# A change to a kernel

A Trainium2 kernel in raw Bass. Each change is traced through the code before it is run; then its result is given, and at the end why.

## The inputs

From the reference program:

~~~python
D_MODEL = 1024
BATCH = 1
SEQ = 256
DEPTH = 1
PLE_DIM = 256
MOBA_HEADS = 8
MOBA_HEAD_DIM = 64
MOBA_BLOCK = 256
MOBA_TOPK = 3
MOBA_Q_CHUNK = 32
ROPE_THETA = 500000.0
PARTIAL_ROT = MOBA_HEAD_DIM // 4
MOBA_W = MOBA_HEADS * MOBA_HEAD_DIM
MLA_HEADS = 8
MLA_Q_LORA = 512
MLA_KV_LORA = 256
MLA_NOPE = 64
MLA_ROPE = 32
MLA_V = 64
MLA_QK = MLA_NOPE + MLA_ROPE
MLA_ROPE_THETA = 10000.0
ATTN_Q_BLOCK = 128
PEER_HEADS = 8
PEER_N_KEYS = 128
PEER_N_EXPERTS = PEER_N_KEYS * PEER_N_KEYS
PEER_KEY_DIM = 256
PEER_TOPK = 16
PEER_TOKEN_CHUNK = 128
N_BRANCH = 2
IN_SPLITS = [MOBA_W, 2 * MOBA_W, 3 * MOBA_W, 3 * MOBA_W + MLA_Q_LORA,
             3 * MOBA_W + MLA_Q_LORA + MLA_KV_LORA,
             3 * MOBA_W + MLA_Q_LORA + MLA_KV_LORA + MLA_ROPE,
             3 * MOBA_W + MLA_Q_LORA + MLA_KV_LORA + MLA_ROPE + D_MODEL]
IN_COLS = 3 * MOBA_W + MLA_Q_LORA + MLA_KV_LORA + MLA_ROPE + N_BRANCH * D_MODEL
DEEPNORM_ALPHA = (2.0 * DEPTH) ** 0.25
NEG_INF = -1e30
def setup_inputs(seed: int = 0) -> dict:
    key = jax.random.key(seed)
    ks = jax.random.split(key, 24)
    f32 = jnp.float32
    L, D = DEPTH, D_MODEL
    def nrm(k, shape, scale):
        return jax.random.normal(k, shape, f32) * scale
    return {
        "x": nrm(ks[0], (BATCH, SEQ, D), 1.0),
        "p": nrm(ks[1], (DEPTH, BATCH, SEQ, PLE_DIM), 1.0),
        "w_in": nrm(ks[2], (L, D, IN_COLS), D ** -0.5),
        "b_gates": nrm(ks[3], (L, N_BRANCH, D), 0.02),
        "mla_q_norm": 1.0 + nrm(ks[4], (L, MLA_Q_LORA), 0.02),
        "w_q_up": nrm(ks[5], (L, MLA_Q_LORA, MLA_HEADS * MLA_QK), MLA_Q_LORA ** -0.5),
        "mla_kv_norm": 1.0 + nrm(ks[6], (L, MLA_KV_LORA), 0.02),
        "w_kv_up": nrm(ks[7], (L, MLA_KV_LORA, MLA_HEADS * (MLA_NOPE + MLA_V)), MLA_KV_LORA ** -0.5),
        "w_branch_moba": nrm(ks[8], (L, MOBA_W, D), MOBA_W ** -0.5),
        "w_branch_mla": nrm(ks[9], (L, MLA_HEADS * MLA_V, D), (MLA_HEADS * MLA_V) ** -0.5),
        "w_out": nrm(ks[10], (L, D, D), D ** -0.5 * DEEPNORM_BETA),
        "ln1_g": 1.0 + nrm(ks[11], (L, D), 0.02),
        "ln1_b": nrm(ks[12], (L, D), 0.02),
        "peer_w_q": nrm(ks[13], (L, D, PEER_HEADS * PEER_KEY_DIM), D ** -0.5),
        "peer_sub_keys": nrm(ks[14], (L, PEER_HEADS, 2, PEER_N_KEYS, PEER_KEY_DIM // 2), (PEER_KEY_DIM // 2) ** -0.5),
        "peer_u": nrm(ks[15], (L, PEER_N_EXPERTS, D), D ** -0.5),
        "peer_v": nrm(ks[16], (L, PEER_N_EXPERTS, D), DEEPNORM_BETA),
        "w_ple_proj": nrm(ks[17], (L, PLE_DIM, D), PLE_DIM ** -0.5 * DEEPNORM_BETA),
        "w_ple_gate": nrm(ks[18], (L, D, D), D ** -0.5),
        "b_ple_gate": nrm(ks[19], (L, D), 0.02),
        "ln2_g": 1.0 + nrm(ks[20], (L, D), 0.02),
        "ln2_b": nrm(ks[21], (L, D), 0.02),
    }
def setup_inputs(seed=0):
    import zlib
    import numpy as np
    out = dict(_drawn_inputs(seed))
    spreads = {}
    factors = {'b_gates': 8.0,
     'mla_q_norm': 7.383,
     'mla_kv_norm': 5.68,
     'b_ple_gate': 30.446,
     'ln2_g': 8.792,
     'ln2_b': 8.126}
    for name, (base, spread) in spreads.items():
        noise = np.random.default_rng([zlib.crc32(name.encode()), seed]).standard_normal(out[name].shape)
        drawn = base * np.exp(spread * noise) if base else spread * noise
        out[name] = __import__('jax').numpy.asarray(drawn.astype(out[name].dtype))
    for name, factor in factors.items():
        out[name] = (out[name] * factor).astype(out[name].dtype)
    return out
~~~

## The kernel

This version passes the check below. Parts that the changes do not touch are left out, as marked.

~~~python
from contextlib import ExitStack
import numpy as np
import concourse.bass as bass
from concourse import mybir
P = 128
D = 1024
T = 256
NT = T // P
KD = D // P
H = 8
DH = 64
ROT = DH // 4
QLORA, KVLORA, ROPE = 512, 256, 32
DQK = DH + ROPE
W = H * DH
Q0, K0, V0, CQ0, CKV0, KR0 = 0, W, 2 * W, 3 * W, 3 * W + QLORA, 3 * W + QLORA + KVLORA
TOK = KR0 + ROPE
IN_COLS = TOK + 2 * D
CHUNK = 256
PH = 8
NK = 128
DKH = 128
HP = 2 * PH
TK = 16
SLOTS = PH * TK
PLE = 256
OHT = 8
HEADS_AHEAD = 3
SIMS_AFTER = {3: 0, 8: 1, 12: 2}
BLOCKS = 4
FIRST = 4
SCORES_AHEAD = HEADS_AHEAD + 1
SLOTS_P = HEADS_AHEAD + 1
AHEAD = 24
AHEAD_LOW = 20
ALPHA = 2.0 ** 0.25
LN_EPS, RMS_EPS = 1e-5, 1e-6
NEG = -1e30
LOWEST = -3.0e38
# ... lines 40 to 43 left out
ALU = mybir.AluOpType
ACT = mybir.ActivationFunctionType
AX_X = mybir.AxisListType.X
C_ID, C_MASK, C_IOTA, C_ROPE = 0, P, P + T, 2 * P + T
ROPE_W = 2 * ROT + 2 * ROPE
C_COLS = C_ROPE + NT * ROPE_W
B_GATE, B_QN, B_KVN = 0, 2 * KD, 2 * KD + QLORA // P
B_COLS = B_KVN + KVLORA // P
KB = 1024
class Banks:
    def __init__(self, ctx, nc, psum, order):
        self.psum = psum
        self.full = [ctx.enter_context(nc.semaphore(f"bank_full{b}")) for b in range(8)]
        self.drained = [ctx.enter_context(nc.semaphore(f"bank_drained{b}")) for b in range(8)]
        self.order = order
        self.at = {name: g for g, name in enumerate(order)}
    def fill(self, pe, name):
        g = self.at[name]
        if g >= 8:
            pe.wait_ge(self.drained[g % 8], g // 8)
        return self.psum[g % 8]
    def filled(self, name, last):
        last.then_inc(self.full[self.at[name] % 8], 1)
    def read(self, eng, name):
        g = self.at[name]
        eng.wait_ge(self.full[g % 8], g // 8 + 1)
        return self.psum[g % 8]
    def drain(self, name, last):
        last.then_inc(self.drained[self.at[name] % 8], 1)
    def await_drained(self, eng, name):
        g = self.at[name]
        eng.wait_ge(self.drained[g % 8], g // 8 + 1)
class Steps:
    def __init__(self, ctx, nc, name):
        self.sem = ctx.enter_context(nc.semaphore(name))
        self.n = 0
    def done(self, ins):
        ins.then_inc(self.sem, 1)
        self.n += 1
    def wait(self, eng):
        eng.wait_ge(self.sem, self.n)
def over(eng, lo, hi, step, unroll=4):
    rounds = (hi - lo) // unroll
    if rounds:
        with eng.Fori(0, rounds) as i:
            for r in range(unroll):
                step(i * unroll + (lo + r), lo + r)
    for b in range(lo + rounds * unroll, hi):
        step(b, b)
# ... lines 93 to 120 left out
def memory(nc):
    m = {}
    base = -(-nc.sbuf_base // 32) * 32
    def put(name, shape, off, dt=F32):
        size = int(np.prod(shape[1:])) * (2 if dt == BF16 else 4)
        m[name] = nc.alloc_sbuf_tensor_at(name, shape, dt, offset=base + off)
        return off + -(-size // 32) * 32
# ... lines 128 to 166 left out
    assert base + o <= nc.sbuf_usable_end, o
    put("G", [P, NK, T], 0)
    o = put("subk", [P, HP, NK], 8 * KB)
    o = put("pqT", [P, HP, T], o)
    o = put("sims", [P, NT, HP, NK], o)
    o = put("sims2", [P, 4, NK], o)
    assert o <= 64 * KB, o
    o = put("b_hi", [P, 4, KD, P], 64 * KB, F32R)
    o = put("b_lo", [P, 4, KD, P], o, F32R)
    o = put("b_raw", [P, BLOCKS, KD, P], 112 * KB)
    assert o <= 128 * KB, o
    put("ahead", [P, AHEAD_LOW, T], 128 * KB)
    put("ahead_high", [P, AHEAD - AHEAD_LOW, T], 172 * KB)
    o = put("cand", [P, 2, TK * TK], 148 * KB)
    o = put("cand2", [P, 2, TK * TK], o)
# ... lines 182 to 193 left out
    o = put("pstat", [P, 2, NT, PH], o)
    o = put("oh1_plain", [P, 2, NK, OHT], 148 * KB, BF16)
    assert o == 152 * KB, o
    o = put("gateT", [P, T], o)
    o = put("keys", [P, 2, T], o, BF16)
    o = put("iota_t", [P, NK, OHT], o, BF16)
    o = put("oh1", [P, 2, OHT, NK], o)
    o = put("oh2", [P, 2, OHT, NK], o)
    assert o <= 172 * KB, o
    put("oh2_plain", [P, 2, NK, OHT], 192 * KB, BF16)
    o = put("u_raw", [P, 2, KD, P], 128 * KB)
    o = put("u_hi", [P, 2, KD, P], o, F32R)
# ... lines 206 to 215 left out
    assert o <= 196 * KB, o
    put("v_deep", [P, 2, D], 0)
    o = put("w_g_raw", [P, KD, D], 0)
    o = put("w_g_hi", [P, KD, D], o, F32R)
# ... lines 220 to 232 left out
def made_ahead(m, b):
    if isinstance(b, int) and b >= AHEAD_LOW:
        return m["ahead_high"][:, b - AHEAD_LOW, :]
    return m["ahead"][:, bass.ds(b, 1), :].rearrange("p o t -> p (o t)")
def rope(nc, dve, steps, src, dst, tmp, table, heads, rot, last):
    half = rot // 2
    cos = table[:, 0:rot].unsqueeze(1).to_broadcast([P, heads, rot])
    sin = table[:, rot:2 * rot].unsqueeze(1).to_broadcast([P, heads, rot])
    a, b = tmp
    steps.done(nc.vector.tensor_tensor(a, src, cos, ALU.mult))
    steps.done(nc.vector.tensor_tensor(b[:, :, 0:half], src[:, :, half:rot], sin[:, :, 0:half], ALU.mult))
    steps.done(nc.vector.tensor_tensor(b[:, :, half:rot], src[:, :, 0:half], sin[:, :, half:rot], ALU.mult))
    steps.wait(dve)
    last.done(nc.vector.tensor_tensor(dst, a, b, ALU.add))
    last.wait(dve)
def half_stats(nc, steps, st, z, c):
    steps.done(nc.vector.bn_stats(st[:, 6 * c:6 * c + 6], z[:, c * 512:(c + 1) * 512]))
# ... lines 250 to 264 left out
PAIRS = [(n, c) for n in range(NT) for c in range(2)]
HALVES = (slice(0, KD // 2), slice(KD // 2, KD))
QUP = ((0, 5 * DQK), (5 * DQK, H * DQK))
W_STARTS = list(range(0, KR0, CHUNK)) + list(range(TOK, IN_COLS, CHUNK))
W_WIDTHS = [CHUNK] * (KR0 // CHUNK - 1) + [CHUNK + ROPE] + [CHUNK] * (2 * D // CHUNK)
TOK_CHUNKS = KR0 // CHUNK
GPC = CHUNK // P
CQ_CHUNK = CQ0 // CHUNK
def front(nc, io, m, bank, block_in):
# ... lines 274 to 281 left out
    with ExitStack() as ctx:
        def sem(name):
            return ctx.enter_context(nc.semaphore(name))
# ... lines 285 to 310 left out
        def _(sp):
            xT = io["xT"].rearrange("(k p) t -> p k t", p=P)
            w_in = io["w_in"].rearrange("(k p) c -> p k c", p=P)
            for i, half in enumerate(HALVES):
                sp.dma_start(m["xT"][:, half], xT[:, half]).then_inc(x_in[i], 16)
                sp.dma_start(m["w_raw"][:, 0, half, 0:CHUNK], w_in[:, half, 0:CHUNK]).then_inc(w_first_in[i], 16)
            for c in range(n_chunks):
                if c == 2:
                    sp.wait_ge(w_first_ok, 2)
                if c > 2:
                    sp.wait_ge(w_ok, c - 2)
                a, w = W_STARTS[c], W_WIDTHS[c]
                if c:
                    sp.dma_start(m["w_raw"][:, c % 2, :, 0:w], w_in[:, :, a:a + w]).then_inc(w_in_sem[c % 2], 16)
                if c == 1:
                    sp.dma_start(m["consts"][:], io["consts"]).then_inc(c_in, 16)
                    sp.dma_start(m["cols"][:], io["cols"]).then_inc(b_in, 16)
                if 4 <= c < 4 + QLORA // P:
                    k = c - 4
                    sp.dma_start(m["w_q_up"][:, k, :], io["w_q_up"][k * P:(k + 1) * P, :]).then_inc(wq_in, 16)
                if 11 <= c < 11 + KVLORA // P:
                    k = c - 11
                    sp.dma_start(m["w_kv_up"][:, k, :], io["w_kv_up"][k * P:(k + 1) * P, :]).then_inc(wkv_in, 16)
            for b, w in enumerate(("w_branch_moba", "w_branch_mla")):
                sp.dma_start(m["w_br"][:, b], io[w].rearrange("(k p) c -> p k c", p=P)).then_inc(wb_in, 16)
            for j in (13, 15):
                bank.read(sp, ("gate", j))
            sp.dma_start(m["w_out"][:], io["w_out"].rearrange("(k p) c -> p k c", p=P)).then_inc(wo_in, 16)
            sp.dma_start(m["x_tok"][:], io["x"].rearrange("(n p) d -> p n d", p=P)).then_inc(xt_in, 16)
            sp.dma_start(m["ln1"][:, 0, :], io["ln1_g"].partition_broadcast(P)).then_inc(ln_in, 16)
            sp.dma_start(m["ln1"][:, 1, :], io["ln1_b"].partition_broadcast(P)).then_inc(ln_in, 16)
            bank.read(sp, ("br", KD - 1))
            for b in range(FIRST + BLOCKS):
                if b >= BLOCKS:
                    sp.wait_ge(b_first_ok, b - BLOCKS + 1)
                sp.dma_start(m["b_raw"][:, b % BLOCKS], io["peer_wqT"][b]).then_inc(block_in[b % BLOCKS], 16)
        @block.tensor
        def _(pe):
            def split_matmul(out, w, x, k, last):
                nc.tensor.matmul(out, w[0], x[0], start=(k == 0), stop=False)
                nc.tensor.matmul(out, w[0], x[1], start=False, stop=False)
                return nc.tensor.matmul(out, w[1], x[0], start=False, stop=last)
            def gate(j):
                c = TOK_CHUNKS + j // GPC
                if j % GPC == 0:
                    pe.wait_ge(w_ok, c)
                ps = bank.fill(pe, ("gate", j))
                cols = slice(j % GPC * P, (j % GPC + 1) * P)
                for k in range(KD):
                    last = split_matmul(ps[:, 0:T], [m[w][:, c % 2, k, cols] for w in ("wi_hi", "wi_lo")],
                                        [m[x][:, k, :] for x in ("x_hi", "x_lo")], k, k == KD - 1)
                bank.filled(("gate", j), last)
            def turn(name, blocks, width=P):
                ps = bank.fill(pe, name)
                for i, b in enumerate(blocks):
                    last = nc.tensor.transpose(ps[0:width, i * P:(i + 1) * P], b, ident)
                bank.filled(name, last)
# ... lines 368 to 409 left out
            KK = KVLORA // P
# ... lines 411 to 432 left out
            def operands(h):
                if h < H:
                    r = slice(DH * (h % 2), DH * (h % 2) + DH)
                    return m["qT"][r, h // 2, :], m["kT"][r, h // 2, :]
                return m["qmT"][0:DQK, h - H, :], m["kmT"][0:DQK, h - H, :]
# ... lines 438 to 453 left out
                bank.filled(("S", h), nc.tensor.matmul(ps[:, P:P + T], q[:, P:T], k[:, :], start=True, stop=True))
            def values(h):
                bank.await_drained(pe, ("PT", h))
                v = (lambda n: tok[:, n, V0 + h * DH:V0 + (h + 1) * DH]) if h < H else \
                    (lambda n: m["vm"][:, n, (h - H) * DH:(h - H + 1) * DH])
                pT = m["probsT"][:, h % HEADS_AHEAD]
                ps = bank.fill(pe, ("Y", h))
                nc.tensor.matmul(ps[0:DH, 0:P], v(0), pT[:, 0, :], start=True, stop=True)
                nc.tensor.matmul(ps[0:DH, P:T], v(0), pT[:, 1, :], start=True, stop=False)
                last = nc.tensor.matmul(ps[0:DH, P:T], v(1), pT[:, 2, :], start=False, stop=True)
                bank.filled(("Y", h), last)
# ... lines 465 to 475 left out
            for c in range(KD):
                pe.wait_ge(wb_ok, c + 1)
                ps = bank.fill(pe, ("br", c))
                for b in range(2):
                    K = W // P
# ... lines 481 to 499 left out
        def _(act):
            def copy_out(name, dst, src):
                bank.drain(name, nc.scalar.activation(dst, src(bank.read(act, name)), ACT.Copy))
            def w_hi(c):
                act.wait_ge(w_in_sem[c % 2], 16 * ((c + 1) // 2))
                if c >= 2:
                    used = c - 2
                    bank.read(act, ("tok", used, NT - 1) if used < TOK_CHUNKS
                              else ("gate", GPC * (used - TOK_CHUNKS) + GPC - 1))
                w = W_WIDTHS[c]
                nc.scalar.activation(m["wi_hi"][:, c % 2, :, 0:w], m["w_raw"][:, c % 2, :, 0:w],
                                     ACT.Copy).then_inc(w_hi_ok, 1)
# ... lines 512 to 517 left out
            for c in range(TOK_CHUNKS):
                a, w = W_STARTS[c], W_WIDTHS[c]
                for n in range(NT):
                    copy_out(("tok", c, n), tok[:, n, a:a + w], lambda ps: ps[:, 0:w])
                w_hi(c + 2)
            squares = m["scratch"]
# ... lines 524 to 535 left out
            def gate(j):
                ps = bank.read(act, ("gate", j))
                bank.drain(("gate", j), nc.scalar.activation(m["sigT"][:, j // KD, j % KD, :], ps[:, 0:T], ACT.Sigmoid,
                                                             bias=m["cols"][:, B_GATE + j:B_GATE + j + 1]))
                c = TOK_CHUNKS + j // GPC + 2
                if j % GPC == GPC - 1 and c < n_chunks:
                    w_hi(c)
            for j in range(8):
                gate(j)
            copy_out(("krT",), m["kmT"][DH:DQK, :, :], lambda ps: ps[0:ROPE, 0:T].unsqueeze(1).to_broadcast([ROPE, H, T]))
            for j in range(8, 12):
                gate(j)
# ... lines 548 to 550 left out
            for n in range(NT):
                for c, (a, b) in enumerate(QUP):
                    copy_out(("qup", n, c), m["qm"][:, n, a:b], lambda ps: ps[:, 0:b - a])
            for g in range(H // 2):
                copy_out(("knT", g), m["kmT"][0:DH, 2 * g:2 * g + 2, :],
                         lambda ps: ps[0:DH, :].rearrange("p (e t) -> p e t", e=2))
            for n in range(NT):
                copy_out(("vm", n), m["vm"][:, n, :], lambda ps: ps[:, 0:W])
            for j in range(12, 16):
                gate(j)
            for n in range(NT):
                for c in range(2):
                    copy_out(("qmT", n, c), m["qmT"][0:DQK, 4 * c:4 * c + 4, n * P:(n + 1) * P],
                             lambda ps: ps[0:DQK, :].rearrange("p (h t) -> p h t", h=4))
            def expo(h):
                act.wait_ge(nmax.sem, h + 1)
                for n in range(NT):
                    w = (n + 1) * P
                    pr = m["probs"][:, h % SLOTS_P, n, 0:w]
                    last = nc.scalar.activation(pr, pr, ACT.Exp, bias=nmx[:, 2 * h + n:2 * h + n + 1],
                                                accum_out=den[:, 2 * h + n:2 * h + n + 1])
                last.then_inc(exped, 1)
            def y_hi(h):
                ps = bank.read(act, ("Y", h))
                r = slice(DH * (h % 2), DH * (h % 2) + DH)
                nc.scalar.activation(m["yT_hi"][r, h // H, h % H // 2, :], ps[0:DH, 0:T], ACT.Copy).then_inc(y_hi_ok, 1)
            def wb_hi(c):
                if c == 0:
                    act.wait_ge(wb_in, 32)
                    bank.read(act, ("S", 2 * H - 1))
                if c >= 2:
                    bank.read(act, ("br", c - 2))
                nc.scalar.activation(m["wb_hi"][:, c % 2].rearrange("p (b k) e -> p b k e", b=2),
                                     m["w_br"][:, :, :, c * P:(c + 1) * P], ACT.Copy).then_inc(wb_hi_ok, 1)
            expo(0)
            expo(1)
            for h in range(2 * H):
# ... lines 588 to 593 left out
                if h >= HEADS_AHEAD:
                    bank.read(act, ("Y", h - HEADS_AHEAD))
                copy_out(("PT", h), m["probsT"][:, h % HEADS_AHEAD].rearrange("p a b -> p (a b)"), lambda ps: ps[:, 0:3 * P])
            y_hi(2 * H - 2)
            y_hi(2 * H - 1)
# ... lines 599 to 615 left out
            def table(n, rot):
                o = C_ROPE + n * ROPE_W + (0 if rot == ROT else 2 * ROT)
                return m["consts"][:, o:o + 2 * rot]
            def temps(heads, rot):
                return [x[:, 0:heads * rot].rearrange("p (h d) -> p h d", d=rot) for x in tmp]
            def w_lo(c):
                dve.wait_ge(w_hi_ok, c)
                w = W_WIDTHS[c]
                nc.vector.tensor_tensor(m["wi_lo"][:, c % 2, :, 0:w], m["w_raw"][:, c % 2, :, 0:w],
                                        m["wi_hi"][:, c % 2, :, 0:w].bitcast(F32), ALU.subtract).then_inc(w_ok, 1)
# ... lines 626 to 696 left out
            def normalise(h):
                dve.wait_ge(exped, h + 1)
                dv.done(nc.vector.reciprocal(rden[:, 2 * h:2 * h + 2], den[:, 2 * h:2 * h + 2]))
                dv.wait(dve)
                for n in range(NT):
                    pr = m["probs"][:, h % SLOTS_P, n, 0:(n + 1) * P]
                    last = nc.vector.tensor_scalar(pr, pr, rden[:, 2 * h + n:2 * h + n + 1], None, ALU.mult)
                probs_ok.done(last)
            def keep_y(h):
                ps = bank.read(dve, ("Y", h))
                r = slice(DH * (h % 2), DH * (h % 2) + DH)
                dve.wait_ge(y_hi_ok, h + 1)
                bank.drain(("Y", h), nc.vector.tensor_tensor(
                    m[f"yT_lo{h // H}"][r, h % H // 2, :], ps[0:DH, 0:T],
                    m["yT_hi"][r, h // H, h % H // 2, :].bitcast(F32), ALU.subtract))
            def wb_lo(c):
                dve.wait_ge(wb_hi_ok, c + 1)
                nc.vector.tensor_tensor(m["wb_lo"][:, c % 2].rearrange("p (b k) e -> p b k e", b=2),
                                        m["w_br"][:, :, :, c * P:(c + 1) * P],
                                        m["wb_hi"][:, c % 2].bitcast(F32).rearrange("p (b k) e -> p b k e", b=2),
                                        ALU.subtract).then_inc(wb_ok, 1)
# ... lines 718 to 765 left out
def split_product(nc, out, w_hi, w_lo, x_hi, x_lo):
    for k in range(KD):
        nc.tensor.matmul(out, w_hi[:, k, :], x_hi[:, k, :], start=(k == 0), stop=False)
        nc.tensor.matmul(out, w_hi[:, k, :], x_lo[:, k, :], start=False, stop=False)
        last = nc.tensor.matmul(out, w_lo[:, k, :], x_hi[:, k, :], start=False, stop=(k == KD - 1))
    return last
def route(nc, io, m, bank, b_in, v_in):
    consts = m["consts"]
    ident, iota = consts[:, C_ID:C_ID + P], consts[:, C_IOTA:C_IOTA + NK]
    iota16 = consts[:, C_IOTA:C_IOTA + TK]
    GT = 4
    RINGS = 2
    RAW, RING = BLOCKS, 4
    BODY = RINGS * OHT
    BANKS = BODY // GT
    with ExitStack() as ctx:
        def sem(name):
            return ctx.enter_context(nc.semaphore(name))
# ... lines 784 to 800 left out
        def _(sp):
            def load(src, base):
                def step(b, s):
                    sp.wait_ge(b_ok, b + base + 1)
                    sp.dma_start(m["b_raw"][:, s % RAW], src[bass.ds(b, 1)].rearrange("o p k e -> (o p) k e")
                                 ).then_inc(b_in[s % RAW], 16)
                return step
            sp.dma_start(m["subk"][:], io["subkT"].rearrange("h d n -> d h n")).then_inc(subk_in, 16)
            over(sp, FIRST + RAW, HP, load(io["peer_wqT"], 0))
            over(sp, 0, AHEAD, load(io["uT"], HP))
            sp.wait_ge(oh1_ok, T // OHT + RINGS)
            sp.dma_start(m["v_raw"][:, 0], io["v"][0]).then_inc(v_in[0], 16)
        @block.gpsimd
        def _(pool):
            def split_lo(b, s):
                pool.wait_ge(b_hi_ok, b + 1)
                pool.wait_ge(b_done, b + 1)
                nc.gpsimd.tensor_tensor(m["b_lo"][:, s % RING], m["b_raw"][:, s % RAW],
                                        m["b_hi"][:, s % RING].bitcast(F32), ALU.subtract).then_inc(b_ok, 1)
            over(pool, FIRST, HP + AHEAD, split_lo)
        @block.tensor
        def _(pe):
            def product(b, s, out):
                if not (isinstance(b, int) and b < FIRST):
                    pe.wait_ge(b_ok, b + 1 + RAW)
                return split_product(nc, out, m["b_hi"][:, s % RING], m["b_lo"][:, s % RING], m["h_hi"], m["h_lo"])
            def similarities(c):
                if c == 0:
                    pe.wait_ge(subk_in, 16)
                for i in range(4):
                    bank.await_drained(pe, ("pq", 4 * c + i))
                for n in range(NT):
                    ps = bank.fill(pe, ("sim", n, c))
                    for i in range(4):
                        hp = 4 * c + i
                        last = nc.tensor.matmul(ps[:, i * NK:(i + 1) * NK], m["pqT"][:, hp, n * P:(n + 1) * P],
                                                m["subk"][:, hp, :], start=True, stop=True)
                    bank.filled(("sim", n, c), last)
            for hp in range(HP):
                bank.filled(("pq", hp), product(hp, hp, bank.fill(pe, ("pq", hp))[:, 0:T]))
                if hp in SIMS_AFTER:
                    similarities(SIMS_AFTER[hp])
            similarities(3)
            spare = [len(bank.order) + n for n in range(2)]
            for n in range(2):
                name = bank.order[spare[n] - 8]
                bank.await_drained(pe, name)
            def activations(b, s):
                pe.wait_ge(a_gelu, b + 1)
                product(b + HP, s, bank.psum[spare[s % 2] % 8][:, 0:T]).then_inc(b_done, 1)
            over(pe, 0, AHEAD, activations)
            pe.wait_ge(a_gelu, AHEAD + 2)
            for w in range(3):
                if w < 2:
                    pe.wait_ge(keys_ok.sem, 2)
                else:
                    pe.wait_ge(slot_ok.sem, 1)
                ps = bank.fill(pe, ("slotT", w))
                for n in range(NT):
                    last = nc.tensor.transpose(ps[:, n * P:(n + 1) * P], m["slot"][:, w, n, :], ident)
                bank.filled(("slotT", w), last)
            for w in range(3):
                bank.await_drained(pe, ("slotT", w))
            with pe.Fori(0, T // BODY) as i:
                for g in range(BANKS):
                    pe.wait_ge(g_free, i * BANKS + g + 1)
                    slot, t0 = g * GT // OHT, g * GT % OHT
                    if t0 == 0:
                        pe.wait_ge(oh1_ok, i * RINGS + RINGS + slot + 1)
                        pe.wait_ge(oh_ready, i * RINGS + RINGS + slot + 1)
                    for j in range(GT):
                        last = nc.tensor.matmul(bank.psum[g][:, j * NK:(j + 1) * NK], m["oh2"][:, slot, t0 + j, :],
                                                m["oh1"][:, slot, t0 + j, :], start=True, stop=True)
                    last.then_inc(g_full, 1)
        @block.scalar
        def _(act):
            act.sem_inc(b_hi_ok, FIRST)
            act.sem_inc(b_ok, RAW + FIRST)
            act.sem_inc(b_done, RING)
            act.sem_inc(a_gelu, 2)
            def split_hi(b, s):
                act.wait_ge(b_in[s % RAW], b * 4 + (16 - 4 * (s % RAW)))
                act.wait_ge(b_done, b + 1)
                nc.scalar.activation(m["b_hi"][:, s % RING], m["b_raw"][:, s % RAW], ACT.Copy).then_inc(b_hi_ok, 1)
            def keep_sims(c):
                for n in range(NT):
                    ps = bank.read(act, ("sim", n, c))
                    bank.drain(("sim", n, c), nc.scalar.activation(
                        m["sims"][:, n, 4 * c:4 * c + 4, :], ps[:, :].rearrange("p (i k) -> p i k", k=NK), ACT.Copy))
            LEAD = FIRST - 1
            for hp in range(HP):
                if hp:
                    split_hi(hp + LEAD, hp + LEAD)
                ps = bank.read(act, ("pq", hp))
                act.sem_inc(b_done, 1)
                bank.drain(("pq", hp), nc.scalar.activation(m["pqT"][:, hp, :], ps[:, 0:T], ACT.Copy))
                if hp in SIMS_AFTER:
                    keep_sims(SIMS_AFTER[hp])
            keep_sims(3)
            def gelu(b, s):
                act.wait_ge(b_done, b + HP + 1 + RING)
                nc.scalar.activation(made_ahead(m, b),
                                     bank.psum[(len(bank.order) + s % 2) % 8][:, 0:T],
                                     ACT.Gelu).then_inc(a_gelu, 1)
            over(act, 0, AHEAD - LEAD, lambda b, s: (split_hi(b + HP + LEAD, s + LEAD), gelu(b, s)))
            for b in range(AHEAD - LEAD, AHEAD):
                gelu(b, b)
            nc.scalar.activation(m["small"][:, 156:157], ident[:, 0:1], ACT.Exp)
            act.wait_ge(exp_in.sem, 1)
            nc.scalar.activation(m["ex"][:], m["ex"][:], ACT.Exp).then_inc(exp_ok, 1)
            for w in range(3):
                bank.await_drained(act, ("slotT", w))
            act.sem_inc(g_free, BANKS)
            act.sem_inc(g_full, BANKS)
            act.sem_inc(oh1_ok, RINGS)
            act.sem_inc(oh_ready, RINGS)
            def widen(j, s):
                act.wait_ge(plain1_ok, j + 1)
                act.wait_ge(g_full, j * (OHT // GT) + OHT // GT)
                nc.scalar.activation(m["oh1"][:, s % RINGS], m["oh1_plain"][:, s % RINGS].rearrange("p k t -> p t k"),
                                     ACT.Copy).then_inc(oh1_ok, 1)
            def store(j, s):
                for g in range(OHT // GT):
                    act.wait_ge(g_full, j * (OHT // GT) + BANKS + g + 1)
                    nc.scalar.activation(m["G"][:, :, bass.ds(j * OHT + GT * g, GT)],
                                         bank.psum[(s % RINGS) * (OHT // GT) + g][:, :].rearrange("p (t i) -> p i t", t=GT),
                                         ACT.Copy).then_inc(g_free, 1)
            last = T // OHT - 1
            widen(0, 0)
            over(act, 0, last, lambda j, s: (widen(j + 1, s + 1), store(j, s)), unroll=RINGS)
            store(last, last)
        @block.vector
        def _(dve):
            def top16(rows):
# ... lines 935 to 946 left out
                dv.wait(dve)
            dv.done(nc.vector.tensor_copy(m["iota_t"][:], iota.unsqueeze(2).to_broadcast([P, NK, OHT])))
            heads = [P, NT * PH, TK]
            all_best, ex = (m[x][:].rearrange("p n h k -> p (n h) k") for x in ("best", "ex"))
# ... lines 951 to 985 left out
                        dv.done(nc.vector.tensor_tensor(
                            eq4, eq4, tf4[:, :, e, :].unsqueeze(2).to_broadcast([P, 2, TK, TK]), ALU.mult))
                    dv.wait(dve)
                    for e in range(2):
                        (keys_ok if final else dv).done(nc.vector.tensor_reduce(m["slot"][:, e, n, c * q:(c + 1) * q], m["eq"][:, e],
                                                        AX_X, ALU.add))
            dve.wait_ge(exp_ok, 1)
            dv.done(nc.vector.tensor_reduce(total, ex, AX_X, ALU.add))
            dv.wait(dve)
            dv.done(nc.vector.reciprocal(inverse, total))
            dv.wait(dve)
            slot_ok.done(nc.vector.tensor_tensor(m["slot"][:, 2].rearrange("p n (h k) -> p (n h) k", h=PH), ex,
                                                 inverse.unsqueeze(2).to_broadcast(heads), ALU.mult))
            for w, dst in enumerate((m["keys"][:, 0, :], m["keys"][:, 1, :], m["gateT"][:])):
                ps = bank.read(dve, ("slotT", w))
                bank.drain(("slotT", w), nc.vector.tensor_copy(dst, ps[:, 0:T]))
            for w in range(3):
                bank.await_drained(dve, ("slotT", w))
            rows = [P, NK, OHT]
            with dve.Fori(0, T // BODY) as i:
                for s in range(RINGS):
                    t = bass.ds(i * BODY + s * OHT, OHT)
                    dve.wait_ge(oh_ready, i * RINGS + s + 1)
                    nc.vector.tensor_tensor(m["oh2_plain"][:, s], m["iota_t"][:],
                                            m["keys"][:, 1, t].unsqueeze(1).to_broadcast(rows),
                                            ALU.is_equal).then_inc(plain2_ok, 1)
                    dve.wait_ge(oh1_ok, i * RINGS + s + 1)
                    nc.vector.tensor_tensor(m["oh1_plain"][:, s], m["iota_t"][:],
                                            m["keys"][:, 0, t].unsqueeze(1).to_broadcast(rows),
                                            ALU.is_equal).then_inc(plain1_ok, 1)
                    dve.wait_ge(plain2_ok, i * RINGS + s + 1)
                    dve.wait_ge(g_full, i * BANKS + (s + 1) * (OHT // GT))
                    nc.vector.tensor_tensor(m["oh2"][:, s], m["oh2_plain"][:, s].rearrange("p k t -> p t k"),
                                            m["gateT"][:, t].unsqueeze(2).to_broadcast([P, OHT, NK]),
                                            ALU.mult).then_inc(oh_ready, 1)
def experts(nc, io, m, bank, v_in):
    acts = [bank.psum[b][:, 0:T] for b in range(4)]
    prods = [bank.psum[b][:, T:2 * T] for b in range(4)]
    out = [[bank.psum[4 + 2 * n + c] for c in range(2)] for n in range(NT)]
    BANKS = 4
    RING = 2
    RAW_OVER = RING * KD * P // T
    HI_OVER = 2 * RAW_OVER
    DEEP = 2 * 4 * D // T // 4
    with ExitStack() as ctx:
        def sem(name):
            return ctx.enter_context(nc.semaphore(name))
        u_in = [sem(f"u_slot{k}") for k in range(RING)]
        v_deep_in = [sem(f"v_deep_slot{k}") for k in range(4)]
        v_late_in = [sem(f"v_late_slot{k}") for k in range(2)]
        u_hi_ok, v_hi_ok = sem("u_hi_ready"), sem("v_hi_ready")
        u_ok, v_ok = sem("u_split"), sem("v_split")
        gelu_ok, prod_ok, w_hi_ok = sem("gelu_ready"), sem("gated_ready"), sem("w_hi_ready")
        w_ok = sem("w_split")
        uh_done, wv_done = sem("uh_done"), sem("wv_done")
        tail_in = sem("tail_operands_in")
        gate_in = sem("w_ple_gate_in")
        gate_hi_ok = sem("w_ple_gate_hi")
        SLICES = 75
        SPLITS = SLICES + BANKS
        block = ctx.enter_context(nc.Block())
        def loads(b, s):
            return b * 8 + (16 - 8 * (s % 2))
        def v_early(b, s):
            return m["v_raw"][:, s % 2], v_in[s % 2], loads(b, s)
        def v_deep(b, s):
            slot = m["v_raw"][:, s % 4] if s % 4 < 2 else m["v_deep"][:, s % 4 - 2]
            return slot, v_deep_in[s % 4], (b - DEEP) * 4 + (16 - 4 * (s % 4))
        def v_late(b, s):
            return m["v_raw"][:, s % 2], v_late_in[s % 2], loads(b - (AHEAD - 1), s - (AHEAD - 1))
        @block.sync
        def _(sp):
            def load_v(b, s, where):
                slot, arrived, _ = where(b, s)
                sp.dma_start(slot, io["v"][bass.ds(b, 1)].rearrange("o p d -> (o p) d")).then_inc(arrived, 16)
            def load_v2(b, s, where):
                sp.wait_ge(v_ok, b + 1)
                load_v(b, s, where)
            def load_v4(b, s):
                sp.wait_ge(v_ok, b - 4 + 1 + RING)
                load_v(b, s, v_deep)
            def load_u(b, s):
                sp.wait_ge(u_ok, b - AHEAD + 1)
                sp.dma_start(m["u_raw"][:, s % RING], io["uT"][bass.ds(b, 1)].rearrange("o p k e -> (o p) k e")
                             ).then_inc(u_in[s % RING], 16)
            def load(b, s):
                load_v2(b, s, v_late)
                load_u(b + 1, s + 1)
            for b in range(1, DEEP):
                load_v2(b, b, v_early)
            for b in range(DEEP, DEEP + 2):
                load_v2(b, b, v_deep)
            sp.wait_ge(prod_ok, DEEP)
            for b in range(DEEP + 2, DEEP + 4):
                load_v(b, b, v_deep)
            over(sp, DEEP + 4, AHEAD - 1, load_v4)
            sp.wait_ge(prod_ok, RAW_OVER)
            over(sp, AHEAD - 1, SLICES, load)
            w_g = io["w_ple_gate"].rearrange("(k p) c -> p k c", p=P)
            sp.sem_inc(gate_in, 16)
            with sp.Fori(0, KD) as i:
                for r in range(BANKS):
                    load(i * BANKS + (SLICES + r), SLICES + r)
                sp.wait_ge(gate_in, i * 16 + 16)
                sp.dma_start(m["w_g_raw"][:, bass.ds(i, 1), :], w_g[:, bass.ds(i, 1), :]).then_inc(gate_in, 16)
            after = SLICES + KD * BANKS
            over(sp, after, after + BANKS, load)
            sp.dma_start(m["w_ple_proj"][:], io["w_ple_proj"].rearrange("(k p) c -> p k c", p=P)).then_inc(tail_in, 16)
            sp.dma_start(m["pT"][:], io["pT"].rearrange("(k p) t -> p k t", p=P)).then_inc(tail_in, 16)
            over(sp, after + BANKS, NK - 1, load)
            for j, w in enumerate(("b_ple_gate", "ln2_g", "ln2_b")):
                sp.dma_start(m["rows"][:, j, :], io[w].partition_broadcast(P)).then_inc(tail_in, 16)
            load_v2(NK - 1, NK - 1, v_late)
            sp.wait_ge(tail_in, 16 * 5)
        @block.tensor
        def _(pe):
            def activations(b, s):
                pe.wait_ge(u_ok, b - AHEAD + 1 + RING)
                pe.wait_ge(w_ok, b + 1)
                split_product(nc, acts[s % BANKS], m["u_hi"][:, s % RING], m[f"u_lo{s % RING}"],
                              m["h_hi"], m["h_lo"]).then_inc(uh_done, 1)
            def values(b, s):
                first = isinstance(b, int) and b == 0
                v = s % RING
                pe.wait_ge(v_hi_ok, b + 1)
                pe.wait_ge(w_hi_ok, b + 1)
                for w, x, start, tiles in (("w_hi", "v_hi", first, (0, 1)), ("w_hi", "v_lo", False, (1, 0)),
                                           ("w_lo", "v_hi", False, (0, 1))):
                    if x == "v_lo":
                        pe.wait_ge(v_ok, b + 1 + RING)
                    if w == "w_lo":
                        pe.wait_ge(w_ok, b + 1 + BANKS)
                    for n in tiles:
                        for c in range(2):
                            last = nc.tensor.matmul(out[n][c][:, :], m[w][:, v, n * P:(n + 1) * P],
                                                    m[x][:, v, c * 512:(c + 1) * 512],
                                                    start=start, stop=False, skip_group_check=True)
                last.then_inc(wv_done, 1)
            for b in range(3):
                values(b, b)
            over(pe, 3, AHEAD - 1, values)
            over(pe, AHEAD - 1, NK - 1, lambda b, s: (activations(b + 1, s + 1), values(b, s)))
            values(NK - 1, NK - 1)
        @block.scalar
        def _(act):
            for free, depth in ((u_ok, RING), (v_ok, RING), (uh_done, RING), (wv_done, RING), (w_ok, BANKS)):
                act.sem_inc(free, depth)
            def u_hi(b, s):
                act.wait_ge(u_in[s % RING], loads(b - AHEAD, s))
                act.wait_ge(uh_done, b - AHEAD + 1)
                nc.scalar.activation(m["u_hi"][:, s % RING], m["u_raw"][:, s % RING], ACT.Copy).then_inc(u_hi_ok, 1)
            def gelu(b, s):
                act.wait_ge(uh_done, b - AHEAD + 1 + RING)
                nc.scalar.activation(acts[s % BANKS], acts[s % BANKS], ACT.Gelu).then_inc(gelu_ok, 1)
            def v_and_w_hi(b, s, where=v_late):
                raw, arrived, count = where(b, s)
                act.wait_ge(arrived, count)
                act.wait_ge(wv_done, b + 1)
                nc.scalar.activation(m["v_hi"][:, s % RING], raw, ACT.Copy).then_inc(v_hi_ok, 1)
                act.wait_ge(prod_ok, b + 1)
                nc.scalar.activation(m["w_hi"][:, s % RING], prods[s % BANKS], ACT.Copy).then_inc(w_hi_ok, 1)
            over(act, 0, DEEP, lambda b, s: v_and_w_hi(b, s, v_early))
            over(act, DEEP, AHEAD - 1, lambda b, s: v_and_w_hi(b, s, v_deep))
            act.wait_ge(prod_ok, HI_OVER)
            u_hi(AHEAD, AHEAD)
            v_and_w_hi(AHEAD - 1, AHEAD - 1)
            def step(b, s):
                u_hi(b + 1, s + 1)
                gelu(b, s)
                v_and_w_hi(b, s)
            over(act, AHEAD, SPLITS, step)
            with act.Fori(0, KD) as i:
                for r in range(BANKS):
                    step(i * BANKS + (SPLITS + r), SPLITS + r)
                act.wait_ge(gate_in, i * 16 + 32)
                nc.scalar.activation(m["w_g_hi"][:, bass.ds(i, 1), :], m["w_g_raw"][:, bass.ds(i, 1), :],
                                     ACT.Copy).then_inc(gate_hi_ok, 1)
            over(act, SPLITS + KD * BANKS, NK - 1, step)
            gelu(NK - 1, NK - 1)
            v_and_w_hi(NK - 1, NK - 1)
        @block.vector
        def _(dve):
            def u_lo(b, s):
                dve.wait_ge(u_hi_ok, b - AHEAD + 1)
                dve.wait_ge(uh_done, b - AHEAD + 1)
                nc.vector.tensor_tensor(m[f"u_lo{s % RING}"][:], m["u_raw"][:, s % RING],
                                        m["u_hi"][:, s % RING].bitcast(F32), ALU.subtract).then_inc(u_ok, 1)
            def gated(b, s, a):
                nc.vector.tensor_tensor(prods[s % BANKS], a, m["G"][:, bass.ds(b, 1), :].rearrange("p o t -> p (o t)"),
                                        ALU.mult).then_inc(prod_ok, 1)
            def v_and_w_lo(b, s, where=v_late):
                v = s % RING
                dve.wait_ge(v_hi_ok, b + 1)
                nc.vector.tensor_tensor(m["v_lo"][:, v], where(b, s)[0], m["v_hi"][:, v].bitcast(F32),
                                        ALU.subtract).then_inc(v_ok, 1)
                dve.wait_ge(w_hi_ok, b + 1)
                nc.vector.tensor_tensor(m["w_lo"][:, v], prods[s % BANKS], m["w_hi"][:, v].bitcast(F32),
                                        ALU.subtract).then_inc(w_ok, 1)
            def step_ahead(b, s, where):
                gated(b, s, made_ahead(m, b))
                v_and_w_lo(b, s, where)
            def step(b, s):
                dve.wait_ge(gelu_ok, b - AHEAD + 1)
                gated(b, s, acts[s % BANKS])
                v_and_w_lo(b, s)
            def with_u(b, s):
                u_lo(b + 1, s + 1)
                step(b, s)
            over(dve, 0, DEEP, lambda b, s: step_ahead(b, s, v_early))
            over(dve, DEEP, AHEAD - 1, lambda b, s: step_ahead(b, s, v_deep))
            gated(AHEAD - 1, AHEAD - 1, made_ahead(m, AHEAD - 1))
            dve.wait_ge(prod_ok, AHEAD)
            u_lo(AHEAD, AHEAD)
            v_and_w_lo(AHEAD - 1, AHEAD - 1)
            over(dve, AHEAD, SPLITS, with_u)
            with dve.Fori(0, KD) as i:
                for r in range(BANKS):
                    with_u(i * BANKS + (SPLITS + r), SPLITS + r)
                dve.wait_ge(gate_hi_ok, i + 1)
                k = bass.ds(i, 1)
                nc.vector.tensor_tensor(m["w_g_lo"][:, k, :], m["w_g_raw"][:, k, :],
                                        m["w_g_hi"][:, k, :].bitcast(F32), ALU.subtract)
            over(dve, SPLITS + KD * BANKS, NK - 1, with_u)
            step(NK - 1, NK - 1)
def tail(nc, io, m, bank):
    ident = m["consts"][:, C_ID:C_ID + P]
    st = m["small"][:, 136:160]
    psum = bank.psum
    with ExitStack() as ctx:
        def sem(name):
            return ctx.enter_context(nc.semaphore(name))
        proj_full = sem("ple_proj_full")
        rT_full, gate_full = sem("rT_full"), sem("ple_gate_full")
        rT_hi_ok, rT_lo_ok = sem("rT_hi_ready"), sem("rT_lo_ready")
        sig_ok, out_done = sem("ple_sigmoid"), sem("out_written")
        var_ok, std_ok = sem("var2_ready"), sem("std2_ready")
        dv = Steps(ctx, nc, "tail_dve")
        r_ok = Steps(ctx, nc, "r_ready")
        logit_ok = Steps(ctx, nc, "ple_logits")
        y_ok = Steps(ctx, nc, "y_ready")
        block = ctx.enter_context(nc.Block())
        pairs = [(n, c) for n in range(NT) for c in range(2)]
        halves = [slice(c * 512, (c + 1) * 512) for c in range(2)]
        @block.tensor
        def _(pe):
            for j, (n, c) in enumerate(pairs):
                pe.wait_ge(r_ok.sem, j + 1)
                for i in range(4):
                    last = nc.tensor.transpose(psum[j][:, i * P:(i + 1) * P],
                                               m["r"][:, n, (4 * c + i) * P:(4 * c + i + 1) * P], ident)
                last.then_inc(rT_full, 1)
            for j, (n, c) in enumerate(pairs):
                for k in range(PLE // P):
                    last = nc.tensor.matmul(psum[4 + j][:, :], m["pT"][:, k, n * P:(n + 1) * P],
                                            m["w_ple_proj"][:, k, halves[c]], start=(k == 0), stop=(k == PLE // P - 1))
                last.then_inc(proj_full, 1)
            for j, (n, c) in enumerate(pairs):
                pe.wait_ge(rT_lo_ok, 2 * (n + 1))
                t = slice(n * P, (n + 1) * P)
                for k in range(KD):
                    nc.tensor.matmul(psum[j][:, :], m["rT_hi"][:, k, t], m["w_g_hi"][:, k, halves[c]],
                                     start=(k == 0), stop=False)
                    nc.tensor.matmul(psum[j][:, :], m["rT_hi"][:, k, t], m["w_g_lo"][:, k, halves[c]],
                                     start=False, stop=False)
                    last = nc.tensor.matmul(psum[j][:, :], m["rT_lo"][:, k, t], m["w_g_hi"][:, k, halves[c]],
                                            start=False, stop=(k == KD - 1))
                last.then_inc(gate_full, 1)
        @block.scalar
        def _(act):
            for j, (n, c) in enumerate(pairs):
                act.wait_ge(rT_full, j + 1)
                nc.scalar.activation(m["rT_hi"][:, 4 * c:4 * c + 4, n * P:(n + 1) * P],
                                     psum[j][:, :].rearrange("p (k t) -> p k t", t=P), ACT.Copy).then_inc(rT_hi_ok, 1)
            for n in range(NT):
                for c in range(2):
                    act.wait_ge(logit_ok.sem, 2 * n + c + 1)
                    x = m["sig"][:, n, halves[c]]
                    nc.scalar.activation(x, x, ACT.Sigmoid).then_inc(sig_ok, 1)
                if n == NT - 1:
                    nc.scalar.activation(st[:, 18:19], ident[:, 0:1], ACT.Sqrt)
                act.wait_ge(var_ok, n + 1)
                nc.scalar.activation(st[:, 15:16], st[:, 14:15], ACT.Sqrt).then_inc(std_ok, 1)
        @block.vector
        def _(dve):
            for j, (n, c) in enumerate(pairs):
                r_ok.done(nc.vector.scalar_tensor_tensor(out=m["r"][:, n, halves[c]], in0=m["h"][:, n, halves[c]],
                                                         scalar=ALPHA, in1=psum[4 + j][:, :],
                                                         op0=ALU.mult, op1=ALU.add))
            for j, (n, c) in enumerate(pairs):
                dve.wait_ge(rT_hi_ok, j + 1)
                hi = m["rT_hi"][:, 4 * c:4 * c + 4, n * P:(n + 1) * P]
                nc.vector.tensor_tensor(m["rT_lo"][:, 4 * c:4 * c + 4, n * P:(n + 1) * P],
                                        psum[j][:, :].rearrange("p (k t) -> p k t", t=P), hi.bitcast(F32),
                                        ALU.subtract).then_inc(rT_lo_ok, 1)
            r_ok.wait(dve)
            for n in range(NT):
                for c in range(2):
                    j = 2 * n + c
                    z = m["z"][:, n, halves[c]]
                    dve.wait_ge(gate_full, j + 1)
                    logit_ok.done(nc.vector.tensor_tensor(m["sig"][:, n, halves[c]], psum[j][:, :],
                                                          m["rows"][:, 0, halves[c]], ALU.add))
                    dve.wait_ge(proj_full, j + 1)
                    dve.wait_ge(sig_ok, j + 1)
                    dv.done(nc.vector.tensor_tensor(z, m["sig"][:, n, halves[c]], psum[4 + j][:, :], ALU.mult))
                    dv.wait(dve)
                    dv.done(nc.vector.tensor_tensor(z, z, m["r"][:, n, halves[c]], ALU.add))
                    dv.wait(dve)
                    half_stats(nc, dv, st, m["z"][:, n, :], c)
                layer_norm(nc, dve, dv, st, m["z"][:, n, :], m["y_out"][:, n, :], m["rows"][:, 1, :],
                           m["rows"][:, 2, :], var_ok, std_ok, n, y_ok)
        @block.sync
        def _(sp):
            for j, (n, c) in enumerate(pairs):
                sp.wait_ge(y_ok.sem, j + 1)
                sp.dma_start(io["out"][n * P:(n + 1) * P, halves[c]], m["y_out"][:, n, halves[c]]).then_inc(out_done, 16)
            sp.wait_ge(out_done, 16 * len(pairs))
def program(nc, io):
    m = memory(nc)
    with ExitStack() as ctx:
        psum = [ctx.enter_context(nc.psum_tensor(f"bank{b}", [P, 512], F32)) for b in range(8)]
        bank = Banks(ctx, nc, psum, group_order())
        b_in = [ctx.enter_context(nc.semaphore(f"block_slot{k}")) for k in range(BLOCKS)]
        v_in = [ctx.enter_context(nc.semaphore(f"v_slot{k}")) for k in range(2)]
        front(nc, io, m, bank, b_in)
        route(nc, io, m, bank, b_in, v_in)
        experts(nc, io, m, bank, v_in)
        tail(nc, io, m, bank)
def constants():
# ... lines 1315 to 1317 left out
    c[:, C_MASK + P:C_MASK + T] = np.where(k <= q, 0.0, NEG)
    c[:, C_IOTA:C_IOTA + NK] = np.arange(NK)
    for n in range(NT):
        o = C_ROPE + n * ROPE_W
# ... lines 1322 to 1328 left out
def kernel(**inputs):
# ... lines 1330 to 1332 left out
    arrays = {
# ... lines 1334 to 1344 left out
        "peer_wqT": i["peer_w_q"][0].reshape(KD, P, HP, DKH).transpose(2, 1, 0, 3),
        "subkT": i["peer_sub_keys"][0].reshape(HP, NK, DKH).transpose(0, 2, 1),
        "uT": i["peer_u"][0].reshape(NK, NK, KD, P).transpose(0, 3, 2, 1),
        "v": i["peer_v"][0].reshape(NK, NK, D),
        "w_ple_proj": i["w_ple_proj"][0],
        "w_ple_gate": i["w_ple_gate"][0],
# ... lines 1351 to 1359 left out
    for name, a in arrays.items():
        a = np.ascontiguousarray(a)
        feeds[f"{name}_dram"] = a
        io[name] = nc.dram_tensor(f"{name}_dram", a.shape, mybir.dt.from_np(a.dtype), kind="ExternalInput").ap()
    io["out"] = nc.dram_tensor("out_dram", (T, D), F32, kind="ExternalOutput").ap()
# ... lines 1365 to 1368 left out
~~~

## The check

Each version is built for the chip and then run in the instruction-level simulator with its race detector on. The run must end, and the outputs must be finite and agree with the reference within bounds. A version can fail by a data race, a semaphore race, a deadlock, NaN or inf, wrong values, a read of memory that it has not written, or a refusal by the build. The simulator fills memory that was never written with NaN and refuses most reads of bytes that still belong to an earlier tile.

## Change 1, to the kernel above

~~~diff
--- before.py
+++ after.py
@@ -1070,7 +1070,7 @@
                              ).then_inc(u_in[s % RING], 16)
             def load(b, s):
                 load_v2(b, s, v_late)
-                load_u(b + 1, s + 1)
+                load_u(b + 2, s + 2)
             for b in range(1, DEEP):
                 load_v2(b, b, v_early)
             for b in range(DEEP, DEEP + 2):
@@ -1078,8 +1078,9 @@
             sp.wait_ge(prod_ok, DEEP)
             for b in range(DEEP + 2, DEEP + 4):
                 load_v(b, b, v_deep)
+            for b in range(AHEAD, AHEAD + RING):
+                load_u(b, b)
             over(sp, DEEP + 4, AHEAD - 1, load_v4)
-            sp.wait_ge(prod_ok, RAW_OVER)
             over(sp, AHEAD - 1, SLICES, load)
             w_g = io["w_ple_gate"].rearrange("(k p) c -> p k c", p=P)
             sp.sem_inc(gate_in, 16)
@@ -1092,10 +1093,11 @@
             over(sp, after, after + BANKS, load)
             sp.dma_start(m["w_ple_proj"][:], io["w_ple_proj"].rearrange("(k p) c -> p k c", p=P)).then_inc(tail_in, 16)
             sp.dma_start(m["pT"][:], io["pT"].rearrange("(k p) t -> p k t", p=P)).then_inc(tail_in, 16)
-            over(sp, after + BANKS, NK - 1, load)
+            over(sp, after + BANKS, NK - 2, load)
             for j, w in enumerate(("b_ple_gate", "ln2_g", "ln2_b")):
                 sp.dma_start(m["rows"][:, j, :], io[w].partition_broadcast(P)).then_inc(tail_in, 16)
-            load_v2(NK - 1, NK - 1, v_late)
+            for b in range(NK - 2, NK):
+                load_v2(b, b, v_late)
             sp.wait_ge(tail_in, 16 * 5)
         @block.tensor
         def _(pe):
@@ -1145,9 +1147,11 @@
                 act.wait_ge(prod_ok, b + 1)
                 nc.scalar.activation(m["w_hi"][:, s % RING], prods[s % BANKS], ACT.Copy).then_inc(w_hi_ok, 1)
             over(act, 0, DEEP, lambda b, s: v_and_w_hi(b, s, v_early))
-            over(act, DEEP, AHEAD - 1, lambda b, s: v_and_w_hi(b, s, v_deep))
+            over(act, DEEP, AHEAD_LOW, lambda b, s: v_and_w_hi(b, s, v_deep))
             act.wait_ge(prod_ok, HI_OVER)
             u_hi(AHEAD, AHEAD)
+            for b in range(AHEAD_LOW, AHEAD - 1):
+                v_and_w_hi(b, b, v_deep)
             v_and_w_hi(AHEAD - 1, AHEAD - 1)
             def step(b, s):
                 u_hi(b + 1, s + 1)
@@ -1192,10 +1196,13 @@
                 u_lo(b + 1, s + 1)
                 step(b, s)
             over(dve, 0, DEEP, lambda b, s: step_ahead(b, s, v_early))
-            over(dve, DEEP, AHEAD - 1, lambda b, s: step_ahead(b, s, v_deep))
+            over(dve, DEEP, AHEAD_LOW, lambda b, s: step_ahead(b, s, v_deep))
+            dve.wait_ge(prod_ok, AHEAD_LOW)
+            u_lo(AHEAD, AHEAD)
+            for b in range(AHEAD_LOW, AHEAD - 1):
+                step_ahead(b, b, v_deep)
             gated(AHEAD - 1, AHEAD - 1, made_ahead(m, AHEAD - 1))
             dve.wait_ge(prod_ok, AHEAD)
-            u_lo(AHEAD, AHEAD)
             v_and_w_lo(AHEAD - 1, AHEAD - 1)
             over(dve, AHEAD, SPLITS, with_u)
             with dve.Fori(0, KD) as i:
~~~

### Trace

1. The diff, in order.
 - Hunk 1, SP `load`: the u block prefetched with v block `b` becomes `b + 2`. It touches `u_raw` (2 slots) and `u_in[0..1]`.
 - Hunk 2, SP: adds `load_u` for `range(AHEAD, AHEAD + RING)` before the `load_v4` loop, and removes `sp.wait_ge(prod_ok, RAW_OVER)`.
 - Hunk 3, SP: `load` now stops at `NK - 2`, and `load_v2` covers 126 and 127 after the `rows` DMAs.
 - Hunk 4, ACT: `u_hi(AHEAD)` with its `prod_ok` wait moves ahead of v blocks 20..22.
 - Hunk 5, DVE: `u_lo(AHEAD)` moves ahead of blocks 20..22, behind `prod_ok >= 20` instead of 24.

2. Constants: AHEAD = 24, AHEAD_LOW = 20, RING = 2, BANKS = 4, RAW_OVER = 2*8*128/256 = 8, HI_OVER = 16, DEEP = 8192/256/4 = 8, SLICES = 75.

3. Removed wait: is `u_raw` still protected from the `ahead` reads under it? `u_raw` takes 2*8*128*4 = 8 KiB at 128 KiB, which is `ahead` blocks 0..7 at 1 KiB each. These are read by `gated(0..7)`. The earlier `sp.wait_ge(prod_ok, DEEP)` waits for 8, the same number as RAW_OVER, and it precedes the new `load_u` calls on SP. The removal costs nothing.

4. SP u loads run by hand.
 - The preload issues b = 24 (slot 0) and b = 25 (slot 1). `sp.wait_ge(u_ok, b - AHEAD + 1)` asks 1 and 2, met by ACT's `act.sem_inc(free, depth)` giving `u_ok` 2 at the start.
 - `over(sp, AHEAD - 1, SLICES, load)` begins at b = 23, so the first `load` calls `load_u(25, 25)`.
 - A middle trip, b = 75 in the Fori, calls `load_u(77)`.
 - Ranges 23..74, 75..106, 107..110 and 111..125 join without a gap, and the last calls `load_u(127)`.
 - The u blocks issued are therefore 24, 25, then 25, 26, ..., 127. Block 25 is issued twice.

5. Does anything order the two DMAs of block 25? Both write `u_raw[:, 1]` and both do `.then_inc(u_in[1], 16)`. The second passes `u_ok >= 2` from the initial credit. It does sit behind `load_v2(23)`, which waits `v_ok >= 24`, that is, 22 `v_lo` subtractions (blocks 0..21) beyond the initial 2. Those depend on v loads and, through DVE's `u_lo(24)`, on `u_hi(24)`, which waits `u_in[0]`. Nothing in that chain waits on `u_in[1]`: its first waiter is `u_hi(25)`, inside ACT's `step(24)`, after block 23. The Trainium skill's page on DMA states that two DMAs on one engine or queue are not ordered in their writes, and that only the completion semaphore orders them. So no wait on `u_in[1]` stands between the two writes of the same 4 KiB per partition. That the bytes are equal does not give an order.

6. Effect on the readers. `u_hi(25)` waits `loads(1, 25)` = 8 + (16 - 8) = 16 on `u_in[1]`. The first copy alone can meet this, so ACT's read of slot 1 is unordered with the second copy's write.

7. Later trips. `u_hi(27)` waits `loads(3, 27)` = 24 + 8 = 32. The two copies of 25 already give 32, while block 27's own DMA brings the count to 48. So ACT may read slot 1 before block 27 lands, and every odd block after it has the same lag of 16. Slot 0 is exact: block 24 waits 16 and block 26 waits 16 + 16 = 32, with one load each.

8. Could the SP order deadlock? `load(24)` needs `v_ok >= 25` (`v_lo(22)`) and `u_ok >= 3` (`u_lo(24)`, early). `load(25)` needs `v_lo(23)` and `u_lo(25)`; DVE does `u_lo(25)` at the head of `with_u(24)`, with block 25 already loaded. `load(26)` needs `v_lo(24)`, whose v block was issued two calls earlier. The chain always moves forward.

9. Hunk 4: v blocks 8..19 run first, then `prod_ok >= 16` covers `ahead` 8..15, lying under `u_hi` at 136..144 KiB. `uh_done` asks 1 with credit 2, and `u_in[0]` asks `loads(0, 24)` = 16. For block 20, `v_deep` asks (20 - 8)*4 + 16 = 64 on slot 0, and blocks 8, 12, 16, 20 supply 64. These counts agree.

10. Hunk 5: `over(dve, 8, 20)` makes three rounds of four, with register indices 8..19 in `ahead`; 20..22 remain Python integers and reach `ahead_high`. `u_lo(24)` waits `u_hi_ok >= 1`, which ACT gives before needing `prod_ok >= 21`, so no cycle forms. Where `u_lo0` lies is in the left-out lines of `memory`; whether 20 suffices rests on that and cannot be settled. `prod_ok >= 20` does cover all of `ahead`'s low part.

11. Hunk 3: before the change `rows` followed `load(126)`; now it follows `load(125)`, whose `load_u(127)` asks the same `u_ok >= 104`, while the last `v_ok` wait drops from 127 to 126. What `rows` overlays is in left-out lines, so nothing is claimed there. v blocks 126 and 127 are each still loaded once.

12. Ranking. The duplicate issue of block 25 occurs on every schedule, and its write to slot 1 has no ordering with ACT's read. The second write comes earliest, when SP runs `load(23)`. The read at `u_hi(25)` and the early read of block 27 come after. The forecast is a data race on `u_raw` slot 1, with a semaphore race on `u_in[1]` as the nearest alternative.

Verdict before the run: it fails with a data race (chance of passing: 4 in 100).

### Result

The version failed with a data race.

~~~text
RaceCondition: Single-core race (core 0)
READ(u_raw_113) without proper synchronization with prior op WRITE(u_raw_113) that updates u_slot1 to 32, but this READ only waited on u_slot1 >= 16. The prior op is SDMA packets on HWDGE queue of SP (qSPDynamicHW) engines 0,1,2,3,4,5,6,7,8,9,10,11,12,13,14,15 (#101 on engine 0).
Prior Instruction I-4255 :  SP DMACopy out=[dt.float32@u_raw_113_set+1024:[[2048, 128], [1, 1024]], R64[SP_bcreg0_lo:SP_bcreg0_hi]] in=[dt.float32@uT_dram_set:R[SP_tmp_4253][[1024, 128], [1, 1024]], R64[SP_bcreg0_lo:SP_bcreg0_hi]] queue=qSPDynamicHW mode=Copy oob_is_err=True cce_op=AluOpType.bypass single_packet=False ant_dge_precooked=True  update:S[u_slot1]+=16
Current Instruction I-5014 : ACT Activation wait:S[uh_done]>=R[Activation_tmp_5011] out=[dt.float32r@u_hi_114_set+1024:[[2048, 128], [1, 1024]]] in=[dt.float32@u_raw_113_set+1024:[[2048, 128], [1, 1024]], 0, 1, 0] func=ActivationFunctionType.Copy  update:S[u_hi_ready]++1
~~~

## Trying a fix

Steps 4 to 6 found this. Prior I-4255 is the second load of block 25, whose register source address places it in the loop; it lifts `u_slot1` to 32. Current I-5014 is `u_hi(25)`, which waited only for 16. Each block needs exactly one load.

~~~diff
--- before.py
+++ after.py
@@ -1082,5 +1082,6 @@
                 load_u(b, b)
             over(sp, DEEP + 4, AHEAD - 1, load_v4)
-            over(sp, AHEAD - 1, SLICES, load)
+            load_v2(AHEAD - 1, AHEAD - 1, v_late)
+            over(sp, AHEAD, SLICES, load)
             w_g = io["w_ple_gate"].rearrange("(k p) c -> p k c", p=P)
             sp.sem_inc(gate_in, 16)
~~~

The preload keeps blocks 24 and 25; v block 23 goes alone, and `load(24)` begins with u block 26. Both slots then match `loads`, and block 27 waits for `u_lo(25)`. Indices 24 to 74 make twelve rounds and three single calls, with slot parity kept. Main risk: the earlier `u_lo(AHEAD)`, whose `u_lo0` placement is left out; it likely lies over low `ahead` blocks that `prod_ok` of 20 covers. Chance of passing: 87 in 100.

The patched version passed the check.

The run confirms that issuing block 25 once removes the race and that no second fault appears in the simulator; the patched version was not run on a chip. It cures the fault and keeps both preloads; v block 23 moves out of the loop, and the calls `load(72)` to `load(74)` become single calls after it, in the same order. The forecast's placement of `u_lo0` was a guess at left-out lines, and no hunk was tested alone. The printed lines show one other place to mend: with block 24 alone preloaded, the first `load` call, at b = 23, would issue block 25 once.

## Why change 1 failed

The deciding rule is that a wait must cover the write whose bytes are then read, and a DMA's write is covered by its full completion count, not by a count that an earlier DMA alone can meet. It comes from the message and from the Trainium skill's page on DMA. Before the change `load` was the only issuer of u loads, so each block came once and `loads` agreed with the count.

A chip could be harmed (not run): that page says two DMAs in flight on one semaphore can fill a wait early, and `u_hi(27)` may read before block 27 lands, as step 7 recounts.

The trace in hindsight. The forecast was right. Step 4 decided it by running `load` at b = 23; step 6 gives the pair that the message names. Step 12 put the second write first; the message names it as the prior op, against ACT's read. The shared counts on `u_in[1]`, with the lag of 16 for odd blocks, are gone from the patched version, where each block is loaded once. Steps 10 (`u_lo0`) and 11 (`rows`) left placements open; the patched version keeps both reorderings and passes the check, which settles them for the simulator only.

To carry over. When a prefetch distance grows and a preload is added, list the block numbers the preload and the first loop trip issue: where the reader's wait counts one load per block, as `loads` does, each must appear once, or the slot's cumulative DMA count runs ahead of that wait.
